# A change to a kernel

A Trainium2 kernel in raw Bass. Each change is traced through the code before it is run; then its result is given, and at the end why.

## The inputs

From the reference program:

~~~python
D_MODEL = 1024
BATCH = 1
SEQ = 256
DEPTH = 2
HEAD_DIM = 64
N_HEADS = D_MODEL // HEAD_DIM
SB_HEADS = N_HEADS // 4
DIL_HEADS = N_HEADS - SB_HEADS
DIL_PATTERNS = ((128, 1), (512, 4), (2048, 16))
DIL_GROUP_HEADS = DIL_HEADS // len(DIL_PATTERNS)
OUT_WIDTH = (SB_HEADS + DIL_GROUP_HEADS) * HEAD_DIM
BLOCK = 128
N_BUCKETS = 32
MAX_DISTANCE = 2048
D_FF = 2816
RWKV_HEAD = 64
RWKV_HEADS = D_MODEL // RWKV_HEAD
D_DECAY_LORA = 64
D_AAA_LORA = 64
D_GATE_LORA = 160
NORM_EPS = 1e-6
GN_EPS = 64e-5
NEG_INF = -1e30
N_EVEN = (DEPTH + 1) // 2
N_ODD = DEPTH // 2
GRID_W = 64
CTX_LEN = 256
Q_BLOCK = 128
ROPE_THETA = 10000.0
EPS = 1e-6
N_MOD = 6
N_BRANCH = 3
CONV_DIM = 512
CONV_WIDTH = 31
MLA_HEADS = 8
MLA_Q_RANK = 384
MLA_KV_RANK = 256
MLA_NOPE = 64
MLA_ROPE = 32
MLA_V = 64
MLA_QK = MLA_NOPE + MLA_ROPE
GQA_HEADS = 8
GQA_KV_HEADS = 2
GQA_HEAD_DIM = 64
GQA_GROUP = GQA_HEADS // GQA_KV_HEADS
FFN_CONV_WIDTH = 3
MLA_SCALE = MLA_QK ** -0.5
def setup_inputs(seed=0):
    out = dict(first_inputs(seed))
    for name, value in second_inputs(seed + 1).items():
        if name != "x":
            out[name + "_2"] = value
    return out
def setup_inputs(seed=0):
    import zlib
    import numpy as np
    out = dict(_drawn_inputs(seed))
    spreads = {}
    factors = {'attn_q_norm': 7.578,
     'attn_k_norm': 7.41,
     'rw_w1': 8.0,
     'rw_w2': 8.0,
     'rw_a1': 3.104,
     'rw_a2': 3.08,
     'rw_kk': 5.546,
     'rw_lnx_g': 2.925,
     'rw_lnx_b': 8.0,
     'ctx_2': 4.494,
     'b_mod_2': 5.698,
     'g_norm1_2': 8.0,
     'g_norm2_2': 3.517,
     'b_gate_2': 8.0,
     'conv_dw_b_2': 8.0,
     'conv_ln_g_2': 8.0,
     'conv_ln_b_2': 8.0,
     'g_q_a_2': 8.0,
     'w_q_b_2': 3.815,
     'g_kv_a_2': 8.0,
     'g_mla_q_2': 8.0,
     'g_mla_k_2': 8.0,
     'g_gqa_q_2': 8.0,
     'g_gqa_k_2': 8.0,
     'ffn_dw_b_2': 8.0}
    for name, (base, spread) in spreads.items():
        noise = np.random.default_rng([zlib.crc32(name.encode()), seed]).standard_normal(out[name].shape)
        drawn = base * np.exp(spread * noise) if base else spread * noise
        out[name] = __import__('jax').numpy.asarray(drawn.astype(out[name].dtype))
    for name, factor in factors.items():
        out[name] = (out[name] * factor).astype(out[name].dtype)
    return out
~~~

## The kernel

This version passes the check below. Parts that the changes do not touch are left out, as marked.

~~~python
from contextlib import ExitStack
import concourse.bass as bass
import concourse.mybir as mybir
import numpy as np
F32 = mybir.dt.float32
F32R = mybir.dt.float32r
BF16 = mybir.dt.bfloat16
ALU = mybir.AluOpType
ACT = mybir.ActivationFunctionType
AX_X = mybir.AxisListType.X
P = 128
D = 1024
KT = D // P
S = 256
# ... lines 15 to 21 left out
SB_HEADS, DIL_HEADS, GROUP = 4, 12, 4
# ... lines 23 to 27 left out
MH, NOPE, ROPE, QK = 8, 64, 32, 96
# ... lines 29 to 38 left out
BLOCKS = 16
# ... lines 40 to 58 left out
SBW = 3 * P
# ... lines 60 to 129 left out
STREAM_H_AT = 29416
ARENA = STREAM_H_AT + KT * S
HALF = TILE // 2
class Link:
    def __init__(self, eng, sem):
        self.eng, self.sem, self.n, self.loop = eng, sem, 0, 0
    def mark(self, ins):
        ins.then_inc(self.sem, 1)
        self.n += 1
    def wait(self):
        self.eng.wait_ge(self.sem, self.loop + self.n)
    def __call__(self, ins):
        self.mark(ins)
        self.wait()
# ... lines 144 to 160 left out
def build(nc, d, out, ffn_tiles, stream_tiles):
    tiles = d["weights"].shape[0]
    ctx = ExitStack()
    with ctx:
        def sb(name, cols, dt=F32, parts=P):
            return ctx.enter_context(nc.sbuf_tensor(name, [parts, cols], dt))
# ... lines 167 to 173 left out
        half_parts = ctx.enter_context(nc.sbuf_tensor("half_parts", [P, 3, 2, HALF], F32R))
# ... lines 175 to 181 left out
        def parts(name, at, *shape):
            return nc.alloc_sbuf_tensor_at(name, [P, *shape], F32R, offset=arena_at + 4 * at)
        act_parts = parts("act_parts", 0, 2, 2, 2 * S)
        stream_high = parts("stream_high", STREAM_H_AT, KT, S)
# ... lines 186 to 191 stand in the diff
            return vec[:, VCOL[name] + i:VCOL[name] + i + 1]
        def C(name, n=P):
            return const[:, CCOL[name]:CCOL[name] + n]
        def carve(at, *shape, parts=P):
            n = int(np.prod(shape))
            v = arena[0:parts, at:at + n]
# ... lines 198 to 214 left out
        bias = carve(18304, DIL_HEADS, SBW)
# ... lines 216 to 219 left out
        one_hot = carve(28544, TOEP, parts=32)
        dmask = carve(28928, TOEP, parts=DIL_HEADS)
        drow = carve(29312, 384, parts=DIL_HEADS)
        rel = carve(29696, DIL_HEADS, parts=32)
# ... lines 224 to 281 left out
        k_m = carve(11752, MH, 2 * S)
        k_g = carve(15848, 2 * S)
        v_m = carve(16360, 2 * NT, MH * HD)
        v_g = carve(18408, 2 * NT, P)
        gates = carve(18920, 24, S)
        q_m = carve(25064, MH, S)
# ... lines 288 to 290 left out
        o_m = carve(29416, 4, S)
        o_g = carve(28136, 4, S)
        branches = carve(5240, KT, S)
        glu = carve(2048, 4, S + TAPS - 1)
        glu_gate = carve(3192, 4, S)
        conv = carve(4216, 4, S)
        sq_g = carve(5240, 5, S)
        stds = carve(6520, 2, S)
        q_sum = carve(8312, 2 * (MH + GH) + 2)
        q_scale = carve(8312 + 2 * (MH + GH) + 2, 2 * (MH + GH))
        std_m = carve(6264, MH, S)
        prob = carve(5240, 2, 2, 512)
        pT = [carve(7288, 2 * NT, S), glu_gate]
        STREAMS = [dict(i=0, x=cx, cond=1, layer=0, slot=0, rope=False, full=True, ready="c_ready", need=0),
                   dict(i=1, x=x[:], cond=0, layer=0, slot=S, rope=True, full=True, ready="x_ready", need=6),
                   dict(i=2, x=cx, cond=1, layer=1, slot=0, rope=False, full=False, ready="c_ready", need=2),
                   dict(i=3, x=x[:], cond=0, layer=1, slot=S, rope=True, full=True, ready="x_ready", need=8)]
        NORMS = {0: 6, 1: 8, 2: 10, 3: 11}
        FULL = {0: 0, 1: 1, 3: 2}
        HEADS = MH + GH
        MM_STREAM, MM_KEYS = 45, 10
# ... lines 312 to 318 stand in the diff
            if t["full"]:
                t["ends"].update({21 + p: 22 + 2 * p for p in range(12)})
            t["mm"] = mm_first
            mm_first += MM_STREAM if t["full"] else MM_KEYS
        loaded = [sem(f"tile_loaded{i}") for i in range(RING)]
        mod_in = [sem(f"mod_loaded{i}") for i in range(2)]
        NAMES = """freed const_loaded x_loaded zero_set act_step dve_step pool_step
            sq_ready ss_ready std_ready h_ready x_ready gate_ready up_ready gate_used act_ready down_done bank_done h_scaled
            mm_ready mm_evac proj_ready bias_in bias_mm bias_row bias_out bias_ready flip_ready flip_used
            v_ready v_evac qk_sq qk_ss qk_std qk_normed sb_z sb_abs sb_log sb_sp sb_cum sb_arg sb_w sb_o merged_ready
            dl_s dl_max dl_e dl_p dl_t dl_pt dl_o out_done
# ... lines 330 to 336 stand in the diff
        block = ctx.enter_context(nc.Block())
        @block.sync
        def _(sp):
            sp.dma_start(x[:], d["x"].rearrange("p (k t) -> p k t", k=KT)).then_inc(s["x_loaded"], 16)
            sp.dma_start(const[:], d["const"]).then_inc(s["const_loaded"], 16)
# ... lines 342 to 357 left out
        def _(pool):
            nc.gpsimd.memset(zero_row[:], 0.0).then_inc(s["zero_set"], 1)
            def ffn(n):
                if n == MOD_FFNS - 1:
                    pool.wait_ge(s["x_ready"], 5 * QUARTERS)
                    pool.dma_start(cx.rearrange("p k t -> p (k t)"), d["ctx"]).then_inc(s["ctx_in"], 16)
                    pool.dma_start(rope, d["rope"]).then_inc(s["ctx_in"], 16)
                if n:
                    pool.wait_ge(s["x_ready"], (0, 2, 3, 5)[n] * QUARTERS)
                for c in range(2):
                    pool.dma_start(cond_row[c], d["cond"][:, c * D:(c + 1) * D].broadcast_to((P, D))).then_inc(s["cond_in"], 16)
                for g in range(MOD_ROUNDS):
                    if g >= 2:
                        pool.wait_ge(s["mod_used"], n * MOD_ROUNDS + g - 1)
# ... lines 372 to 390 left out
            pool.wait_ge(s["mm_evac"], mm0 + 22)
# ... lines 392 to 406 left out
            for p in range(QUARTERS):
                ms = slice(2 * p, 2 * p + 2)
                pool.wait_ge(s["mm_evac"], mm0 + 24 + p)
                nc.gpsimd.tensor_tensor(rw_bonus[:, ms, :], rw_bonus[:, ms, :], rw_g[:, ms, :], ALU.mult).then_inc(s["bonus_gated"], 1)
            ffn(3)
            def gated_channels(t):
                edge = TAPS // 2
                pool.wait_ge(s["mm_evac"], t["mm"] + 11)
                link.mark(nc.gpsimd.memset(glu[:, :, 0:edge], 0.0))
                link.mark(nc.gpsimd.memset(glu[:, :, edge + S:S + 2 * edge], 0.0))
                link.wait()
                nc.gpsimd.tensor_tensor(glu[:, :, edge:edge + S], glu[:, :, edge:edge + S], glu_gate, ALU.mult).then_inc(s["glu_gated"], 1)
# ... lines 419 to 422 left out
        def _(pe):
# ... lines 424 to 434 left out
            def pairs(count, kt, rhs, h_need=None):
                for p in range(count):
                    if mm_n[0] >= 4:
                        pe.wait_ge(s["mm_evac"], mm_n[0] - 3)
                    for m in range(2):
                        for k in range(kt):
                            if h_need is not None and p == m == 0 and k % 2 == 0:
                                pe.wait_ge(s["h_ready"], QUARTERS * (h_need - 1) + k // 2 + 1)
                            mm = pe.matmul(ps[:, mm_n[0] % 4, m * S:(m + 1) * S], w.take(), rhs(k),
                                           start=(k == 0), stop=(k == kt - 1))
                            w.used(mm)
                    mm.then_inc(s["mm_ready"], 1)
                    mm_n[0] += 1
            def project_out(kt, rhs):
                for p in range(4):
                    for m in range(2):
                        for k in range(kt):
                            mm = pe.matmul(ps[:, p, m * S:(m + 1) * S], w.take(), rhs(k), start=(k == 0), stop=(k == kt - 1))
                            w.used(mm)
                    mm.then_inc(s["proj_ready"], 1)
            def ffn(n, h_need):
# ... lines 456 to 462 left out
                def arrived(t, i, half):
                    pe.wait_ge(s["w_low"], 2 * (u0 + t) + half + 1 + 12 * i)
# ... lines 465 to 478 left out
                def first_gate():
                    for m in range(2):
                        pe.wait_ge(s["w_high"], 2 * u0 + m + 1)
                        into = ps[:, 0, m * S:(m + 1) * S]
                        part = lambda which, k: w_parts[:, t0 % 2, which, (m * KT + k) * P:(m * KT + k + 1) * P]
                        for k in range(KT):
                            if m == 0 and k % 2 == 0:
                                warm(3, 1 if k else 5 if n >= 4 else 4)
                                pe.wait_ge(s["h_high"], QUARTERS * n + k // 2 + 1)
# ... lines 488 to 869 left out
            halves = [0]
            def split_block():
                opens = w.n % (BLOCKS // 2) == 0
                if opens:
                    pe.wait_ge(s["half_low"], halves[0] + 1)
                    w.pending = w.pending or w.n % BLOCKS == 0
                    halves[0] += 1
                b = w.n % (BLOCKS // 2) * P
                w.n += 1
                high, low = [half_parts[:, (halves[0] - 1) % 3, part, b:b + P] for part in range(2)]
                return high, low, opens
            def three(into, pairs_of_parts, opens, start, stop):
                for n, (stationary, moving) in enumerate(pairs_of_parts):
                    mm = pe.matmul(into, stationary, moving, start=start and n == 0, stop=stop and n == 2, skip_group_check=True)
                    if n == 0:
                        w.used(mm)
                    if n == 1 and opens:
                        mm.then_inc(s["half_used"], 1)
                return mm
            def split_one(blocks):
                pe.wait_ge(s["mm_evac"], mm_n[0] - 3)
                for m in blocks:
                    for k in range(KT):
                        high, low, opens = split_block()
                        xh, xl = stream_high[:, k, :], stream_low[:, k, :]
# ... lines 895 to 900 left out
            def split_opening(i):
                for m in range(2):
                    into = ps[:, mm_n[0] % 4, m * S:(m + 1) * S]
# ... lines 904 to 912 left out
                    for k, (high, low, opens) in enumerate(blocks):
                        mm = pe.matmul(into, low, stream_high[:, k, :], start=False, stop=False, skip_group_check=True)
                        if opens:
                            mm.then_inc(s["half_used"], 1)
                    for k, (high, low, opens) in enumerate(blocks):
                        if m == 0 and k % 2 == 0:
                            pe.wait_ge(s["stream_h_low"], QUARTERS * i + k // 2 + 1)
                        mm = pe.matmul(into, high, stream_low[:, k, :], start=False, stop=(k == KT - 1), skip_group_check=True)
                mm.then_inc(s["mm_ready"], 1)
                mm_n[0] += 1
            def stream(t):
# ... lines 924 to 933 left out
                pe.wait_ge(s["mm_evac"], mm_n[0] - 3)
                wv = [split_block() for _ in range(KT)]
                for tt in range(NT):
                    for k, (high, low, opens) in enumerate(wv):
                        xh, xl = [v[:, k, tt * P:(tt + 1) * P] for v in (stream_high, stream_low)]
                        mm = three(ps[:, mm_n[0] % 4, tt * S:tt * S + P], ((xh, high), (xl, high), (xh, low)), opens and tt == 0, k == 0, k == KT - 1)
                mm.then_inc(s["mm_ready"], 1)
# ... lines 941 to 944 left out
                pe.wait_ge(s["in_sq"], i + 1)
# ... lines 946 to 955 left out
                pe.matmul(ps[:, 7, 0:S], C("head_ones"), sq_g[:, 4, :], start=True, stop=True).then_inc(s["in_ss"], 1)
# ... lines 957 to 962 left out
                pe.wait_ge(s["in_normed"], 2 * i + 1)
                for p in range(MH // 2):
                    pe.wait_ge(s["mm_evac"], mm_n[0] - 3)
# ... lines 966 to 971 left out
                    mm.then_inc(s["mm_ready"], 1)
                    mm_n[0] += 1
                pe.wait_ge(s["mm_evac"], mm_n[0] - 2)
                for k in range(2):
                    wv = w.take(4)
                    for tt in range(NT):
                        mm = pe.matmul(ps[:, (mm_n[0] + tt) % 4, :], kva[:, k, tt * P:(tt + 1) * P], wv, start=(k == 0), stop=(k == 1))
                        w.used(mm)
                        if k == 1:
                            mm.then_inc(s["mm_ready"], 1)
# ... lines 982 to 1003 left out
                if t["rope"]:
# ... lines 1005 to 1010 left out
                    pe.wait_ge(s["in_normed"], 2 * i + 2)
# ... lines 1012 to 1025 left out
                pe.wait_ge(s["mm_evac"], mm_n[0])
# ... lines 1027 to 1048 left out
                def weigh(j):
                    _, _, b, half = head(j)
                    pe.wait_ge(s["at_pt"], base + j + 1)
                    if j == MH:
                        pe.wait_ge(s["at_out"], 2 * n + 1)
                    o = ps[half * HD:(half + 1) * HD, 6 + b // 2, (b % 2) * S:(b % 2 + 1) * S]
                    for c in range(keys // P):
                        v = v_m[:, c, j * HD:(j + 1) * HD] if j < MH else v_g[:, c, half * HD:(half + 1) * HD]
# ... lines 1057 to 1064 left out
                    if j:
                        weigh(j - 1)
                    if j < HEADS:
                        turn(j)
                pe.wait_ge(s["glu_in"], 4 * (n + 1))
# ... lines 1070 to 1086 stand in the diff
            pe.wait_ge(s["const_loaded"], 32)
            norm(0)
            ffn(0, 1)
            norm(1)
            attention(2)
# ... lines 1092 to 1099 left out
            left = {1: ("c_ready", 2 * QUARTERS), 2: ("x_ready", 8 * QUARTERS), 3: ("mk_std", 3)}
# ... lines 1101 to 1107 left out
        def _(actv):
# ... lines 1109 to 1111 left out
            def norm(n, src, need):
                count = need[1]
                for p in range(QUARTERS):
                    if need[0] in (s["x_ready"], s["c_ready"]):
# ... lines 1116 to 1120 left out
                a(std[:, 0, 0:S], ps[:, 4, 0:S], ACT.Sqrt, bias=NORM_EPS, scale=1.0 / D).then_inc(s["std_ready"], 1)
# ... lines 1122 to 1127 left out
            def splitter(n):
                t0 = ffn_tiles[n]
                def high(t, i=0):
# ... lines 1131 to 1134 left out
                    for cols in (slice(0, TILE // 2), slice(TILE // 2, TILE)):
                        a(w_parts[:, to, 0, cols], ring[:, at, cols], ACT.Copy).then_inc(s["w_high"], 1)
# ... lines 1137 to 1139 left out
                def begin(h_need):
                    for q in range(QUARTERS):
                        actv.wait_ge(s["h_ready"], QUARTERS * (h_need - 1) + q + 1)
                        a(h_parts[:, 0, 2 * q:2 * q + 2, :], h[:, 2 * q:2 * q + 2, :], ACT.Copy).then_inc(s["h_high"], 1)
                    high(1)
                return high, high_first, begin
            def ffn(n, h_need):
                base = n * FPAIRS
                high, _, begin = splitter(n)
                def step(j, buf, i, t, tiles=3, first=False):
# ... lines 1150 to 1152 left out
                    a(silu_g[:, buf, :], ps[:, 2 * buf, :], ACT.Silu).then_inc(s["gate_used"], 1)
# ... lines 1154 to 1157 left out
                actv.wait_ge(s["cond_in"], 32 * (n + 1))
                a(cond_row[0], cond_row[0], ACT.Silu)
                a(cond_row[1], cond_row[1], ACT.Silu).then_inc(s["cond_ready"], 1)
# ... lines 1161 to 1165 left out
            def copy_pairs(dsts, func=ACT.Copy):
                for dst in dsts:
                    actv.wait_ge(s["mm_ready"], mm_n[0] + 1)
                    a(dst, ps[:, mm_n[0] % 4, :].rearrange("p (m t) -> p m t", m=2), func).then_inc(s["mm_evac"], 1)
                    mm_n[0] += 1
            def attention():
                for p in range(8):
                    if p >= 2:
                        actv.wait_ge(s["mm_ready"], p + 1)
                        a(sq_pair[:, p - 2, :], ps[:, p % 4, :], ACT.Square).then_inc(s["qk_sq"], 1)
                    copy_pairs([qk[:, 2 * p:2 * p + 2, :]])
                for g in range(2):
                    for p in ((0, 1, 2, 3), (4, 5))[g]:
# ... lines 1179 to 1181 left out
                        a(std[:, p % 2, :], ps[:, p % 4, :], ACT.Sqrt, bias=NORM_EPS, scale=1.0 / HD).then_inc(s["qk_std"], 1)
                    actv.wait_ge(s["v_ready"], g + 1)
                    a(val[:, :, 512 * g:512 * g + 512], ps[:, 4 + 2 * g:6 + 2 * g, :], ACT.Copy).then_inc(s["v_evac"], 1)
# ... lines 1185 to 1188 left out
                a(z_log, z_abs, ACT.Ln, bias=1.0).then_inc(s["sb_log"], 1)
                def take_biases(banks):
                    for b in banks:
# ... lines 1192 to 1194 left out
                        a(bias[:, 2 * b:2 * b + 2, 0:P], rows[:, :, P:S], ACT.Copy).then_inc(s["flip_used"], 1)
# ... lines 1196 to 1206 left out
                for j in range(GROUP):
# ... lines 1208 to 1213 left out
                    a(probT[:, j % 2], ps[:, b:b + 3, 0:SBW], ACT.Copy).then_inc(s["dl_pt"], 1)
            def rwkv(h_need):
                mm0 = mm_n[0]
                def evac(dst, func, bias=0.0, last=True, rows=P, m=None, incs=1):
                    actv.wait_ge(s["mm_ready"], mm_n[0] + 1)
# ... lines 1219 to 1221 left out
                    if last:
                        ins.then_inc(s["mm_evac"], incs)
# ... lines 1224 to 1305 left out
                a(y[:, 4:8, P:S], ps[:, 1, :].rearrange("p (m t) -> p m t", m=4), ACT.Copy).then_inc(s["rw_ys2"], 1)
# ... lines 1307 to 1311 left out
                a(root16, ps[0:RW_HEADS, 4, 0:S], ACT.Sqrt, bias=GN_EPS, scale=1.0 / HD).then_inc(s["rw_sqrt"], 1)
                for p in range(1, 4):
                    evac(rw_g[:, 2 * p:2 * p + 2, :], ACT.Copy)
            def conv_ffn(n, t):
                base, at = n * FPAIRS, (n - 4) * FPAIRS
                high, _, _ = splitter(n)
                def step(j, buf, i, t, first=False):
                    def side_out(side, need, done):
                        actv.wait_ge(s[need], base + j + 1)
                        a(gp[buf][:, 2 * side:2 * side + 2, 1:S + 1], ps[:, 2 * buf + side, :].rearrange("p (m t) -> p m t", m=2),
                          ACT.Copy).then_inc(s[done], 1)
                    if not first:
                        actv.wait_ge(s["conv_done"], 4 * (at + j - 1))
                    side_out(0, "gate_ready", "gate_used")
                    high(t, i)
                    actv.wait_ge(s["conv_done"], 4 * (at + j) + 2)
                    if not first:
                        actv.wait_ge(s["act_ready"], base + j - 1)
                    a(silu_g[:, buf, :], tc[buf][:, 0:2, :].rearrange("p m t -> p (m t)"), ACT.Silu).then_inc(s["silu_ready"], 1)
# ... lines 1331 to 1345 left out
            halves = [0]
            def high_halves(t, upto):
                while halves[0] < t["half"] + upto:
                    u = halves[0]
                    tile, half = divmod(t["halves"][u - t["half"]], 2)
                    tile += stream_tiles[t["i"]]
                    actv.wait_ge(loaded[tile % RING], 16 * (tile // RING + 1))
                    if u >= 3:
                        actv.wait_ge(s["half_used"], u - 1)
                    a(half_parts[:, u % 3, 0, :], ring[:, tile % RING, half * HALF:(half + 1) * HALF], ACT.Copy).then_inc(s["half_high"], 1)
                    halves[0] += 1
# ... lines 1357 to 1360 left out
            def stream(t):
                i, full, slot, l = t["i"], t["full"], t["slot"], t["layer"]
                def evac(dst, func=ACT.Copy, bias=0.0, last=True, rows=slice(0, P), cols=slice(0, 512), fold=2, square=None, squared=None, gain=None):
                    ahead(t)
                    actv.wait_ge(s["mm_ready"], mm_n[0] + 1)
# ... lines 1366 to 1376 left out
                    if last:
                        ins.then_inc(s["mm_evac"], 1)
# ... lines 1379 to 1385 left out
                actv.wait_ge(s["mm_ready"], mm_n[0] + 1)
                a(k_m[NOPE:QK, :, slot:slot + S], ps[NOPE:QK, mm_n[0] % 4, S:2 * S].unsqueeze(1).broadcast_to((ROPE, MH, S)), ACT.Copy)\
                    .then_inc(s["mm_evac"], 1)
# ... lines 1389 to 1396 left out
                actv.wait_ge(s["mm_ready"], mm_n[0] + 1)
                a(v_g[:, slot // P:slot // P + NT, :], ps[:, mm_n[0] % 4, :].rearrange("p (m t) -> p m t", m=2)[:, :, 0:P], ACT.Copy)\
                    .then_inc(s["mm_evac"], 1)
# ... lines 1400 to 1405 left out
                actv.wait_ge(s["in_ss"], i + 1)
                root = lambda dst, src, n: a(dst, src, ACT.Sqrt, bias=NORM_EPS, scale=1.0 / n)
                root(stds[:, 0, :], ps[:, 4, 0:S], KVR)
                root(stds[:, 1, :], ps[:, 7, 0:S], HD).then_inc(s["in_std"], 1)
# ... lines 1410 to 1429 left out
                actv.wait_ge(s["mm_evac"], mm_n[0])
# ... lines 1431 to 1435 left out
                actv.wait_ge(s["in_normed"], 2 * i + 2)
                actv.wait_ge(s["mk_ss"], i + 1)
                root(std_flat, sums, QK).then_inc(s["mk_std"], 1)
                if full:
                    merge_gates(2, 10)
                    actv.wait_ge(s["glu_gated"], n + 1)
# ... lines 1442 to 1444 left out
                def exponentials(j):
# ... lines 1446 to 1448 left out
                    for tt in range(NT):
                        ins = a(prob[:, j % 2, tt, 0:keys], ps[:, 2 * (j % 2) + tt, 0:keys], ACT.Exp, bias=nmax[:, j % 2, tt:tt + 1],
# ... lines 1451 to 1453 left out
                for j in range(HEADS):
                    if j + 1 < HEADS:
                        exponentials(j + 1)
                    actv.wait_ge(s["at_t"], base + j + 1)
                    if j >= 2:
# ... lines 1459 to 1470 stand in the diff
                conv_ffn(4 + n, t)
            def high_first(n, sem, count):
                splitter(n)[1](sem, count)
            actv.wait_ge(s["const_loaded"], 32)
# ... lines 1475 to 1479 left out
            high_first(1, s["merged_ready"], 1)
# ... lines 1481 to 1490 left out
            for t in STREAMS:
                high_halves(t, 2)
                if t["i"] in (0, 1, 2):
                    actv.wait_ge(*((s["x_ready"], 6 * QUARTERS), (s["c_ready"], 2 * QUARTERS), (s["x_ready"], 8 * QUARTERS))[t["i"]])
                norm(NORMS[t["i"]], t["x"], (s[t["ready"]], t["need"]) if t["need"] else (s["ctx_in"], 32))
                shifted_high(NORMS[t["i"]], t["layer"], t["cond"], 0, stream_high, "stream_h_high")
                stream(t)
        @block.vector
        def _(dve):
            link = Link(dve, s["dve_step"])
            tt, ts, stt = nc.vector.tensor_tensor, nc.vector.tensor_scalar, nc.vector.scalar_tensor_tensor
# ... lines 1502 to 1508 left out
            def splitter(n):
# ... lines 1510 to 1512 left out
                def low(t, i=0):
                    at, to = (t0 + t) % RING, (t0 + t) % 2
                    for half in range(2):
                        cols = slice(half * TILE // 2, (half + 1) * TILE // 2)
                        dve.wait_ge(s["w_high"], 2 * (u0 + t) + half + 1 + 12 * i)
                        minus(w_parts[:, to, 1, cols], ring[:, at, cols], w_parts[:, to, 0, cols]).then_inc(s["w_low"], 1)
                def begin():
                    for q in range(QUARTERS):
                        ks = slice(2 * q, 2 * q + 2)
                        dve.wait_ge(s["h_high"], QUARTERS * n + q + 1)
                        minus(h_parts[:, 1, ks, :], h[:, ks, :], h_parts[:, 0, ks, :]).then_inc(s["h_low"], 1)
                    low(1)
                def activation(j, buf, gate, up, first):
                    whole = act[:, buf].rearrange("p r t -> p (r t)")
# ... lines 1527 to 1530 left out
                    minus(act_parts[:, buf, 1, :], whole, act_parts[:, buf, 0, :]).then_inc(s["act_ready"], 1)
                return low, begin, activation
            def first_low(n):
                splitter(n)[0](0)
# ... lines 1535 to 1541 left out
            def ffn(n, then=None):
                base = n * FPAIRS
                low, begin, activation = splitter(n)
                def modulate_tile(i, half, q):
                    if q == 0:
                        dve.wait_ge(mod_in[half], 16 * (n * MOD_ROUNDS // 2 + i))
                        if half == 1:
                            dve.wait_ge(s["mod_used"], n * MOD_ROUNDS + 2 * i - 1)
# ... lines 1550 to 1553 left out
                    if q == MOD_GROUP - 1:
                        ins.then_inc(s["mod_used"], 1)
                def step(j, buf, i, t, first=False, mod=False):
                    opens = first and t == 1
# ... lines 1558 to 1574 left out
                dve.wait_ge(s["cond_ready"], n + 1)
                rounds, before = (FPAIRS - 1) // 2 - 1, link.n
                with dve.Fori(1, rounds + 1) as i:
# ... lines 1578 to 1580 left out
                    dve.wait_ge(s["mod_used"], n * MOD_ROUNDS + 2 * i)
                    at = VCOL["mod"] + 4 * MOD_GROUP * (n * MOD_ROUNDS // 2 + i - 1)
                    sums = vec[:, bass.ds(at, 4 * MOD_GROUP)]
                    tt(sums, sums, mod_part.rearrange("p m c -> p (m c)"), ALU.add).then_inc(s["mod_done"], 1)
                    dve.wait_ge(s["mod_done"], n * MOD_ROUNDS // 2 + i)
# ... lines 1586 to 1590 left out
                for b in range(4):
# ... lines 1592 to 1596 left out
                    stt(out=xb, in0=ps[:, 4 + b, :], scalar=0.5, in1=xb, op0=ALU.mult, op1=ALU.add).then_inc(s["x_ready"], 1)
            def add_projection(n):
                for p in range(4):
                    dve.wait_ge(s["proj_ready"], 4 * n + p + 1)
                    xb = x[:, 2 * p:2 * p + 2, :].rearrange("p m t -> p (m t)")
                    tt(xb, xb, ps[:, p, :], ALU.add).then_inc(s["x_ready"], 1)
            def distance_bias():
                dve.wait_ge(s["bias_mm"], 1)
                dve.wait_ge(s["bias_in"], 64)
                tt(drow[:, 0:TOEP], ps[0:DIL_HEADS, 7, 0:TOEP], dmask, ALU.add).then_inc(s["bias_row"], 1)
            def attention(mm0):
# ... lines 1608 to 1610 left out
                for p in range(6):
# ... lines 1612 to 1614 left out
                    dve.wait_ge(s["mm_evac"], 3 + p)
# ... lines 1616 to 1624 left out
                link.wait()
# ... lines 1626 to 1655 left out
                nc.vector.tensor_copy(flat(merged[:, 2:4, :]), ps[:, 7, :]).then_inc(s["merged_ready"], 1)
                first_low(1)
                add_projection(0)
            def rwkv(mm0):
# ... lines 1660 to 1663 left out
                parts = lambda v, n: v.rearrange("p (n t) -> p n t", n=n)
# ... lines 1665 to 1832 left out
            def conv_ffn(n, t):
# ... lines 1834 to 1838 left out
                low, _, activation = splitter(n)
                def step(j, buf, i, t, first=False):
# ... lines 1841 to 1856 left out
                    opens = first and t == 1
# ... lines 1858 to 1862 left out
                    dve.wait_ge(s["silu_ready"], at + j + 1)
                    dve.wait_ge(s["conv_done"], 4 * (at + j) + 4)
# ... lines 1865 to 1890 left out
            halves = [0]
            def lows(t, upto):
                while halves[0] < t["half"] + upto:
                    u = halves[0]
                    tile, half = divmod(t["halves"][u - t["half"]], 2)
                    dve.wait_ge(s["half_high"], u + 1)
                    stt(out=half_parts[:, u % 3, 1, :], in0=ring[:, (stream_tiles[t["i"]] + tile) % RING, half * HALF:(half + 1) * HALF], scalar=1.0,
                        in1=half_parts[:, u % 3, 0, :], op0=ALU.mult, op1=ALU.subtract).then_inc(s["half_low"], 1)
                    halves[0] += 1
# ... lines 1900 to 1902 left out
            def stream(t, mm):
# ... lines 1904 to 1907 left out
                if full:
                    dve.wait_ge(s["in_ss"], i + 1)
# ... lines 1910 to 1912 left out
                dve.wait_ge(s["in_std"], i + 1)
# ... lines 1914 to 1917 left out
                ins.then_inc(s["in_normed"], 1)
# ... lines 1919 to 1921 left out
                scale(key, V("g_gqa_k", l), stds[:, 1, :]).then_inc(s["in_normed"], 1)
                qf, kf = flat(q_m[0:QK]), k_m[0:QK, :, slot:slot + S]
                def depthwise_conv(blocks, taps=range(TAPS)):
                    for tap in taps:
                        for b in blocks:
# ... lines 1927 to 1932 left out
                            if tap == TAPS - 1:
                                ins.then_inc(s["glu_in"], 1)
                            else:
                                link.mark(ins)
                if full:
                    n = FULL[i]
                    dve.wait_ge(s["glu_gated"], n + 1)
# ... lines 1940 to 1960 left out
                def scale_keys():
                    link.wait()
                    scale(kf, V("g_mla_k", l)[0:QK], std_m[0:QK]).then_inc(s["mk_normed"], 1)
# ... lines 1964 to 1974 left out
                else:
# ... lines 1976 to 1979 left out
                    tt(sq[0:QK], fold(ps[0:QK, 4:8, :]), over(sin_m, QK, MH), ALU.mult).then_inc(s["rot_used"], 1)
                    key_reciprocals(range(4, MH))
                    scale_keys()
                    lows(t, 35)
                    link(tt(q_m[0:QK], q_m[0:QK], over(cos_m, QK, MH), ALU.mult))
                    lows(t, 36)
                    dve.wait_ge(s["rot_m_done"], 3 * l + 2)
                    link.mark(tt(sq_g[:, 0:4, :], fold(ps[:, 4:6, :]), over(sin_g, P, 4), ALU.mult))
                    tt(sq_g[:, 4, :], ps[:, 6, 0:S], sin_g, ALU.mult).then_inc(s["rot_used"], 1)
                    lows(t, 37)
                    dve.wait_ge(s["rot_used"], 2 * l + 1)
                    link(tt(qf, qf, flat(sq[0:QK]), ALU.add))
                    lows(t, 38)
                    link.mark(tt(q_g, q_g, over(cos_g, P, 4), ALU.mult))
                    link(tt(key, key, cos_g, ALU.mult))
                    lows(t, 39)
                    dve.wait_ge(s["rot_m_done"], 3 * l + 3)
                    link.mark(tt(sq[0:QK], fold(ps[0:QK, 4:8, :]), over(sin_m, QK, MH), ALU.mult))
                    lows(t, 40)
                    dve.wait_ge(s["mk_normed"], i + 1)
                    link(tt(kf, kf, over(cos_m, QK, MH), ALU.mult))
                    lows(t, 41)
                    dve.wait_ge(s["rot_used"], 2 * l + 2)
                    tt(flat(q_g), flat(q_g), flat(sq_g[:, 0:4, :]), ALU.add)
                    tt(key, key, sq_g[:, 4, :], ALU.add)
                    lows(t, 42)
                    tt(kf, kf, sq[0:QK], ALU.add)
                    lows(t, 44)
                nc.vector.memset(rden, 0.0).then_inc(s["roped"], 1)
                keys, base = slot + S, HEADS * n
                def row_max(j):
                    dve.wait_ge(s["at_s"], base + j + 1)
                    if j >= 2:
                        dve.wait_ge(s["at_e"], base + j - 1)
# ... lines 2014 to 2019 stand in the diff
                    link(nc.vector.reciprocal(rden[:, j % 2, :], rden[:, j % 2, :]))
                    for q in range(NT):
                        ins = ts(prob[:, j % 2, q, 0:keys], prob[:, j % 2, q, 0:keys], rden[:, j % 2, q:q + 1], None, ALU.mult)
                    ins.then_inc(s["at_p"], 1)
                    if j + 1 < HEADS:
                        row_max(j + 1)
                    if t["rope"] and j < MH:
                        depthwise_conv((0, 1, 2), range(23 + j, 24 + j))
                    elif t["rope"]:
# ... lines 2029 to 2034 stand in the diff
                dve.wait_ge(s["glu_sum"], n + 1)
                for b in range(4):
# ... lines 2037 to 2042 stand in the diff
                        dve.wait_ge(s["mm_ready"], at + 1)
# ... lines 2044 to 2065 stand in the diff
                        ins = stt(out=xb, in0=ps[:, p, m * S:(m + 1) * S], scalar=mod[l][:, 16 + 2 * p + m, t["cond"]:t["cond"] + 1], in1=xb,
                                  op0=ALU.mult, op1=ALU.add)
                    ins.then_inc(s[t["ready"]], 1)
                mod_norm(NORMS[i] + 1, t["x"], "g_norm2", l, t["cond"], 1)
                conv_ffn(4 + n, t)
            dve.wait_ge(s["const_loaded"], 32)
            norm(0, x, lambda k: V("ffn_norm", k))
            first_low(0)
            ffn(0)
            norm(1, x, lambda k: V("mix_norm", k))
            attention(0)
            norm(2, x, lambda k: V("ffn_norm", KT + k))
            ffn(1, then=lambda: first_low(2))
            norm(3, x, lambda k: V("ffn_norm", 2 * KT + k))
            ffn(2)
            rwkv(8)
            norm(5, x, lambda k: V("ffn_norm", 3 * KT + k))
            ffn(3, then=lambda: lows(STREAMS[0], 2))
            dve.wait_ge(s["ctx_in"], 32)
# ... lines 2085 to 2104 left out
    cuts, at = {}, 0
# ... lines 2106 to 2146 left out
    for l, full in ((0, True), (0, True), (1, False), (1, True)):
# ... lines 2148 to 2194 left out
~~~

## The check

Each version is built for the chip and then run in the instruction-level simulator with its race detector on. The run must end, and the outputs must be finite and agree with the reference within bounds. A version can fail by a data race, a semaphore race, a deadlock, NaN or inf, wrong values, a read of memory that it has not written, or a refusal by the build. The simulator fills memory that was never written with NaN and refuses most reads of bytes that still belong to an earlier tile.

## Change 1, to the kernel above

~~~diff
--- before.py
+++ after.py
@@ -186,6 +186,10 @@
         stream_low = nc.alloc_sbuf_tensor_at("stream_low", [P, KT, S], F32R, offset=h_at)
         w_parts = parts("w_parts", SPLIT_AT, 2, 2, TILE)
         h_parts = parts("h_parts", SPLIT_AT + 4 * TILE, 2, KT, S)
+        latent_parts = [parts("latent_high", 25064, 4, S), parts("latent_low", 26088, 4, S)]
+        grouped_parts = [parts("grouped_high", 2048, 4, S), parts("grouped_low", 3072, 4, S)]
+        conv_parts = [parts("conv_high", 20968, 4, S), parts("conv_low", 21992, 4, S)]
+        branch_parts = [parts("branch_high", 27112, KT, S), parts("branch_low", STREAM_H_AT, KT, S)]
         ps = ctx.enter_context(nc.psum_tensor("ps", [P, 8, 512], F32))
         scratch = nc.dram_tensor("toeplitz_rows", [DIL_HEADS, 384], F32, kind="Internal")
         def V(name, i=0):
@@ -312,7 +316,7 @@
         mm_first = 8 + 27
         halves_first = 0
         for t in STREAMS:
-            t["halves"] = [*range(20), *range(25, 49)] if t["full"] else [*range(5)]
+            t["halves"] = [*range(20), *range(25, 69)] if t["full"] else [*range(5)]
             t["half"] = halves_first
             halves_first += len(t["halves"])
             t["ends"] = dict(enumerate((2, 4, 6, 8, 10, 11, 12, 14, 16, 18, 20) if t["full"] else (2, 3, 4, 5)))
@@ -330,7 +334,7 @@
             kept_h mix_ready rw_pow rw_decay rw_factor rw_factors rw_sq rw_ss rw_sqrt rw_inverse rw_spread rw_r_out rw_rk rw_bs bonus_sum bonus_done
             bonus_biased rw_turn rw_turned rw_v_turned rwA rwA_copied rwA_masked am_ready inv_B inv_Bs inv_C inv_T top_B top_Bs top_C top_T rw_x rw_xs rw_u rw_us rw_y rw_s rw_ys rw_ys2 rw_s0
             gn_sum gn_mean gn_sq bonus_gated y_ready
-            ctx_in c_ready cond_in cond_ready mod_used mod_done w_high w_low h_high h_low half_high half_low half_used stream_h_high stream_h_low up_used conv_done silu_ready in_sq in_ss in_std in_normed glu_gated glu_in glu_sum glu_sq glu_ss glu_std glu_norm glu_out
+            ctx_in c_ready cond_in cond_ready mod_used mod_done w_high w_low h_high h_low half_high half_low half_used stream_h_high stream_h_low up_used conv_done silu_ready in_sq in_ss in_std in_normed glu_gated glu_in glu_sum glu_sq glu_ss glu_std glu_norm part_high part_low branch_sum
             mq_sq mq_ss q_summed mk_sq mk_ss mk_std mk_normed rot_m_done rot_used roped at_s at_max at_e at_p at_t at_pt at_o at_out""".split()
         sems = {n: sem(n) for n in NAMES}
         s = sems
@@ -1070,17 +1074,34 @@
                 for k in range(4):
                     mm = pe.matmul(ps[:, 4, 0:S], C("ones"), conv[:, k, :], start=(k == 0), stop=(k == 3))
                 mm.then_inc(s["glu_sum"], 1)
-                pairs(4, 4, lambda k: o_m[:, k, :])
+                def branch(number, moving):
+                    pe.wait_ge(s["part_low"], 7 * n + number)
+                    for p in range(4):
+                        pe.wait_ge(s["mm_evac"], mm_n[0] - 3)
+                        for m in range(2):
+                            for k in range(4):
+                                high, low, opens = split_block()
+                                xh, xl = moving[0][:, k, :], moving[1][:, k, :]
+                                mm = three(ps[:, mm_n[0] % 4, m * S:(m + 1) * S], ((high, xh), (high, xl), (low, xh)), opens, k == 0, k == 3)
+                        mm.then_inc(s["mm_ready"], 1)
+                        mm_n[0] += 1
+                branch(1, latent_parts)
                 pe.wait_ge(s["glu_sq"], n + 1)
                 for k in range(4):
                     mm = pe.matmul(ps[:, 5, 0:S], C("ones"), sq[:, k, :], start=(k == 0), stop=(k == 3))
                 mm.then_inc(s["glu_ss"], 1)
-                pe.wait_ge(s["at_out"], 2 * n + 2)
-                pairs(4, 4, lambda k: o_g[:, k, :])
-                pe.wait_ge(s["glu_out"], n + 1)
-                pairs(4, 4, lambda k: conv[:, k, :])
-                pe.wait_ge(s["merged_ready"], 2 + n)
-                project_out(KT, lambda k: branches[:, k, :])
+                branch(2, grouped_parts)
+                branch(3, conv_parts)
+                pe.wait_ge(s["mm_evac"], mm_n[0])
+                for p in range(4):
+                    for m in range(2):
+                        for k in range(KT):
+                            if p == m == 0 and k % 2 == 0:
+                                pe.wait_ge(s["part_low"], 7 * n + 4 + k // 2)
+                            high, low, opens = split_block()
+                            xh, xl = [v[:, k, :] for v in branch_parts]
+                            mm = three(ps[:, p, m * S:(m + 1) * S], ((high, xh), (high, xl), (low, xh)), opens, k == 0, k == KT - 1)
+                    mm.then_inc(s["proj_ready"], 1)
                 w.skip()
                 norm(NORMS[i] + 1)
                 ffn(4 + n, NORMS[i] + 2)
@@ -1459,12 +1480,26 @@
                         actv.wait_ge(s["at_o"], base + j - 1)
                     a(pT[j % 2][:, 0:keys // P, :].rearrange("p c t -> p (c t)"), ps[:, 4:4 + keys // S, :].rearrange("p b t -> p (b t)"), ACT.Copy)\
                         .then_inc(s["at_pt"], 1)
+                    if j == MH + 1:
+                        actv.wait_ge(s["at_out"], 2 * n + 1)
+                        a(latent_parts[0][:], o_m, ACT.Copy).then_inc(s["part_high"], 1)
+                actv.wait_ge(s["at_out"], 2 * n + 2)
+                a(grouped_parts[0][:], o_g, ACT.Copy).then_inc(s["part_high"], 1)
+                high_halves(t, 50)
                 actv.wait_ge(s["glu_ss"], n + 1)
                 root(std[:, 0, 0:S], ps[:, 5, 0:S], CONV).then_inc(s["glu_std"], 1)
+                high_halves(t, 52)
                 actv.wait_ge(s["glu_norm"], n + 1)
                 for k in range(4):
-                    ins = a(conv[:, k, :], conv[:, k, :], ACT.Silu, bias=V("conv_ln_b", 4 * l + k))
-                ins.then_inc(s["glu_out"], 1)
+                    link.mark(a(conv[:, k, :], conv[:, k, :], ACT.Silu, bias=V("conv_ln_b", 4 * l + k)))
+                link.wait()
+                a(conv_parts[0][:], conv, ACT.Copy).then_inc(s["part_high"], 1)
+                high_halves(t, 55)
+                for p in range(4):
+                    high_halves(t, min(56 + p, 58))
+                    actv.wait_ge(s["branch_sum"], 4 * n + p + 1)
+                    a(branch_parts[0][:, 2 * p:2 * p + 2, :], branches[:, 2 * p:2 * p + 2, :], ACT.Copy).then_inc(s["part_high"], 1)
+                high_halves(t, 64)
                 mm_n[0] += 12
                 splitter(4 + n)[1](s["merged_ready"], 2 + n)
                 norm(NORMS[i] + 1, t["x"], (s[t["ready"]], t["need"] + 1))
@@ -2014,6 +2049,10 @@
                     link(nc.vector.tensor_reduce(nmax[:, j % 2, :], ps[:, 2 * (j % 2):2 * (j % 2) + 2, 0:keys], AX_X, ALU.max))
                     stt(out=nmax[:, j % 2, :], in0=nmax[:, j % 2, :], scalar=-1.0, in1=q_scale[:, 2 * j:2 * j + 2], op0=ALU.mult, op1=ALU.mult)\
                         .then_inc(s["at_max"], 1)
+                def low_part(number, into, whole, ms=slice(0, 4)):
+                    dve.wait_ge(s["part_high"], 7 * n + number)
+                    stt(out=into[1][:, ms, :], in0=whole[:, ms, :], scalar=1.0, in1=into[0][:, ms, :], op0=ALU.mult, op1=ALU.subtract)\
+                        .then_inc(s["part_low"], 1)
                 row_max(0)
                 for j in range(HEADS):
                     dve.wait_ge(s["at_e"], base + j + 1)
@@ -2029,6 +2068,10 @@
                         depthwise_conv((3,), range(4 * (j - MH), min(4 * (j - MH) + 4, TAPS)))
                     else:
                         depthwise_conv((3,), range(2 * j, min(2 * j + 2, TAPS)))
+                    if j == 2:
+                        lows(t, 46)
+                    if j == MH + 2:
+                        low_part(1, latent_parts, o_m)
                     if j in (MH, HEADS - 1):
                         dve.wait_ge(s["at_o"], base + (MH if j == MH else HEADS))
                         nc.vector.tensor_copy(flat(o_m if j == MH else o_g), ps[:, 6:8, :].rearrange("p b t -> p (b t)")).then_inc(s["at_out"], 1)
@@ -2037,6 +2080,9 @@
                     link.mark(stt(out=conv[:, b, :], in0=ps[:, 4, 0:S], scalar=-1.0 / CONV, in1=conv[:, b, :], op0=ALU.mult, op1=ALU.add))
                 link.wait()
                 tt(flat(sq[:, 0:4, :]), flat(conv), flat(conv), ALU.mult).then_inc(s["glu_sq"], 1)
+                low_part(2, grouped_parts, o_g)
+                lows(t, 47)
+                pair_of = lambda p: slice(2 * p, 2 * p + 2)
                 for at_b, b in enumerate((1, 2, 0)):
                     for p in range(4):
                         at = mm + 33 + 4 * at_b + p
@@ -2044,22 +2090,32 @@
                         g, o = flat(gates[:, 8 * b + 2 * p:8 * b + 2 * p + 2, :]), flat(branches[:, 2 * p:2 * p + 2, :])
                         if at_b == 0:
                             tt(o, ps[:, at % 4, :], g, ALU.mult).then_inc(s["mm_evac"], 1)
-                            continue
-                        tt(g, ps[:, at % 4, :], g, ALU.mult).then_inc(s["mm_evac"], 1)
-                        dve.wait_ge(s["mm_evac"], at + 1)
-                        if at_b == 2:
-                            link.wait()
-                        link.mark(tt(o, o, g, ALU.add))
+                        else:
+                            tt(g, ps[:, at % 4, :], g, ALU.mult).then_inc(s["mm_evac"], 1)
+                            dve.wait_ge(s["mm_evac"], at + 1)
+                            if at_b == 1:
+                                link.mark(tt(o, o, g, ALU.add))
+                            else:
+                                link.wait()
+                                tt(o, o, g, ALU.add).then_inc(s["branch_sum"], 1)
+                        if at_b == 2 and p:
+                            low_part(3 + p, branch_parts, branches, pair_of(p - 1))
+                        if at_b < 2 or p < 3:
+                            lows(t, 48 + 4 * at_b + p)
+                        if at_b == 1 and p == 2:
+                            low_part(3, conv_parts, conv)
                     if at_b == 0:
                         dve.wait_ge(s["glu_std"], n + 1)
                         link(nc.vector.reciprocal(rstd[:, 0, 0:S], std[:, 0, 0:S]))
                         for c in range(4):
                             ins = scale(conv[:, c, :], V("conv_ln_g", 4 * l + c), rstd[:, 0, 0:S])
                         ins.then_inc(s["glu_norm"], 1)
-                link.wait()
+                low_part(7, branch_parts, branches, pair_of(3))
                 nc.vector.memset(rden, 0.0).then_inc(s["merged_ready"], 1)
-                first_low(4 + n)
                 for p in range(4):
+                    lows(t, min(60 + 2 * p, 64))
+                    if p == 3:
+                        first_low(4 + n)
                     dve.wait_ge(s["proj_ready"], 4 * (2 + n) + p + 1)
                     for m in range(2):
                         xb = t["x"][:, 2 * p + m, :]
~~~

### Trace

1. Hunks in order.
- Allocation: F32R aliases in the arena (words): latent 25064/26088, grouped 2048/3072, conv 20968/21992, branch 27112/29416.
- `t["halves"]`: a full stream goes from 44 to 64 halves.
- Names: `glu_out` goes; `part_high`, `part_low`, `branch_sum` come.
- PE: the three `pairs` calls and `project_out` become three-term split products; waits on `at_out`, `glu_out` and `merged_ready` go.
- ACT: high copies of o_m, o_g, conv and branches, plus `high_halves` up to 64.
- DVE: `low_part`, `lows` 46 to 64, `branch_sum`, and a later `first_low`.

2. Half count. Each branch takes 4·2·4 = 32 blocks, 4 halves; the projection takes 4·2·8 = 64 blocks, 8 halves. 12+8 = 20, and `range(25, 69)` adds 20 to the old 24. Locals 44-47 are branch 1, 48-51 branch 2, 52-55 branch 3, 56-63 the projection. Block order p, m, k matches the removed calls. The last half id is 68, in tile 34; `w.skip()` handles the remainder as before.

3. Do the aliases hit live data?
- Latent 25064-27112 is exactly q_m. ACT writes after `at_out` 2n+1, which DVE gives after `at_o` base+MH, so weigh(7) and the earlier latent scores are finished; matmuls complete in program order by the Trainium skill's TensorE page.
- Grouped 2048-4096 covers glu (2048-3192) and part of glu_gate, which is also `pT[1]`. ACT writes after `at_out` 2n+2: weigh(15) has read pT[1], and DVE's last taps precede that copy in its FIFO.
- Conv 20968-23016 is gates 8..15, the b=1 group. DVE reads that group in the at_b=0 pass, before `glu_norm`; ACT waits for `glu_norm`.
- Branch high 27112-29160 covers o_g (28136-29160) and 1024 words before it, whose carve is in an omitted line. o_g is read by ACT's grouped copy and by `low_part(2)`, both before `branch_sum`.
- Branch low 29416-31464 covers o_m, last read by `low_part(1)`, and stream_high, whose matmuls end before mm 33.
No conflict appears in printed lines.

4. Does w_parts, filled by `high_first` while PE still projects, meet branch_parts? SPLIT_AT is in an omitted line. w_parts takes 4·2048 = 8192 words. The caches k_m to v_g (11752-18920) must survive, and 18920+8192 = 27112 is exactly where branch_high begins, so the chosen offsets fit that placement. h_parts would follow at 27112, but it is filled after `h_scaled` of the norm that follows the projection's residual add. Nothing printed contradicts this; the offset itself is not shown.

5. Can DVE's `lows(t, 46)` at j=2 starve? It needs `half_high` for locals 44 and 45. The first printed ACT call past 44 is `high_halves(t, 50)`, after the attention loop. ACT's `ahead(t)` runs at each evacuation, and its body is omitted. `ends` gives 44 at pair 32, and streams open with `high_halves(t, 2)`; a lead of two halves, clipped by the list length, would reach 46 with the longer list. Half 45 waits for PE to open 43, in pair 32, fed by `lows(t, 44)` before `roped`. The deciding body is hidden, so this stays a risk, not a finding.

6. Attention additions. ACT at j=9 waits `at_out` 2n+1, which DVE gives at j=8 after weigh(7); that needs only `at_pt` 8, already given. DVE `low_part(1)` at j=10 needs `part_high` 7n+1 from ACT's j=9. No cycle.

7. Branch pipeline. Half u needs PE to have opened u-2 (`half_used`, u-1).
- ACT `high_halves(t, 50)` makes 46-49. PE opens 44 and 45 (low 46), then 46 after `lows(t, 47)`.
- at_b=0: p=0 evacuates mm 33 and lows 48, so 47 opens and 49 can be made; p=2 reaches low 50. p=3 needs high 50, from `high_halves(t, 52)` after `glu_ss`. PE gives `glu_ss` after branch 1, needing `glu_sq`, issued earlier by DVE. Half 50 needs 48 opened: mm 37 with `part_low` 7n+2 and low 49, both present. Half 51 needs 49 opened, with low 50 present. Closes.
- at_b=1: p=1 needs high 52, made after ACT's conv copy, which follows `glu_norm`. It needs 50 opened, with low 51 done. p=2 gives `part_low` 7n+3; p=3 needs high 54, so 52 opened, so branch 3 begun: available. Had `low_part(3)` come after p=3's `lows`, it would hang; it comes at p=2.
- at_b=2: p=0 gives `branch_sum` before `lows(t, 56)`; ACT makes 55 when 53 is open (mm 42, low 54). p=1 waits `part_high` 7n+4, then low 57: half 56 needs 54 open, mm 43 with evacuation 40 done. p=2 needs half 57, so 55 open, with low 56 done. p=3 asks no lows. Closes.

8. Projection. PE waits for all evacuations, so banks 0-3 are drained. `part_low` 7n+4..7n+7 matches DVE calls 3+p for p=1..3, then 7. Lows 57 and 58 feed p=0. DVE then lows 60 (halves 58, 59, needing 56 and 57 open), 62 after `proj_ready` 1, 64 after `proj_ready` 2. Half 63 needs 61 open, the end of p=2's predecessor group (58+2, 61 belongs to p=2).
Correction: p=2 uses 60 and 61, so `lows(t, 64)` is called while DVE awaits p=2, and PE can open 60 and 61 on low 62. It closes. `first_low` at p=3 follows ACT's `high_halves(t, 64)` and `merged_ready`, already given.

9. Counters. `part_high` is raised only by ACT and `part_low` only by DVE, seven per full stream: 1, 2, 3, then 4-7; n is 0, 1, 2. `branch_sum` rises 4 per stream. Each `three` raises `w.used` on its first matmul, `half_used` on its second, `mm_ready` on its last. The next stream's `high_halves(t, 2)` starts at the enlarged `t["half"]`, and PE's counter agrees.

10. Same-engine reads. The Trainium skill's VectorE page says DRAIN does not protect a read-after-write. DVE reads of branches in `low_part` follow `part_high`, itself behind `branch_sum`. At at_b=2 `link.wait()` covers o and `mm_evac` covers g. ACT's conv copy follows `link.wait()`; its `link` is defined in omitted lines, but `act_step` exists.

11. Operands and PSUM. The low parts repeat the form used in `lows`: F32 minus F32R into F32R, SBUF only, start partition 0. Start flags clear a bank only at each m's first k; the Trainium skill's PSUM page says the clear removes bits, not data, so the finished m=0 half survives. The products are high·high, high·low and low·high.

12. Weighing. No printed line yields a fault. The riskiest access is branch_high over o_g, closed by `branch_sum` following `low_part(2)`. Remaining risk is the hidden `ahead` lead for halves 44 and 45, which would hang, and the hidden SPLIT_AT. Forecast: the version passes.

Verdict before the run: it passes the check (chance of passing: 77 in 100).

### Result

The version passed the check. It also gave the right result on a Trainium2 chip.

## Why change 1 passed

A near version read memory that it had not written, or went out of bounds:

~~~text
RuntimeError: Attempt to read data for sbuf tensor conv_high_58 (id: 25) accessed memory that's potentially conflicting with
  - branch_high_60 (line 183, 
~~~

From that version to this one:

~~~diff
--- before.py
+++ after.py
@@ -189,6 +189,6 @@
         latent_parts = [parts("latent_high", 25064, 4, S), parts("latent_low", 26088, 4, S)]
         grouped_parts = [parts("grouped_high", 2048, 4, S), parts("grouped_low", 3072, 4, S)]
-        conv_parts = [parts("conv_high", 27112, 4, S), parts("conv_low", 30440, 4, S)]
-        branch_parts = [parts("branch_high", 27112, KT, S), parts("branch_low", 2048, KT, S)]
+        conv_parts = [parts("conv_high", 20968, 4, S), parts("conv_low", 21992, 4, S)]
+        branch_parts = [parts("branch_high", 27112, KT, S), parts("branch_low", STREAM_H_AT, KT, S)]
         ps = ctx.enter_context(nc.psum_tensor("ps", [P, 8, 512], F32))
         scratch = nc.dram_tensor("toeplitz_rows", [DIL_HEADS, 384], F32, kind="Internal")
~~~

The easiest break is the conv parts against the branch parts. ACT writes the first pair of `branch_parts[0]` once `branch_sum` reaches 4n+1. DVE gives that after evacuating only mm 41, the first pair of branch 3. PE may still have to read `conv_parts` for mm 42 and 43, and has not begun mm 44. No wait orders ACT's copy after the last of those reads; mm 44 needs half 55, whose low part DVE makes in `lows(t, 56)`, after that increment.

The near version put `conv_high` at 27112, the same start as `branch_high`. The first copy, 2 x 256 = 512 words, replaced conv blocks k = 0 and 1. The message names exactly this pair: a read of `conv_high_58` conflicting with `branch_high_60`.

Here `conv_parts` lie at 20968 to 23016 and the branch parts at 27112 to 29160 and 29416 to 31464, so they are disjoint. The conv place is gates 8 to 15, which the order `(1, 2, 0)` reads first. ACT waits for `glu_norm`, which DVE gives after that pass. `branch_low` moves from the grouped place onto the dead `o_m` and `stream_high`.

The deciding rule comes from code and message: bytes may be reused only after their last reader.

The trace in hindsight. The forecast was right. Step 3 decided it: conv on gates 8 to 15, released by `glu_norm`, recounts correctly. It did not set `conv_parts` against `branch_parts`, the overlap that broke the near version; step 12 ranked `o_g` riskiest instead.

Step 9 is false: "Each `three` raises" ... "`mm_ready` on its last". The code raises `mm_ready` once per pair, after both m loops, and the projection raises `proj_ready`; `half_used` rises only where `opens`. Step 8's "the end of p=2's predecessor group" is false: half 61 belongs to p=2, as that step itself corrects.

Steps 4 and 5 rested on left-out lines (`SPLIT_AT`, `ahead`); the pass settles both doubts in the simulator, and the chip gave the right result.

To carry over. When a staged product gets high and low buffers aliased into one arena, compare each buffer's last PE read with the first write of the next stage's buffer, since a per-pair semaphore such as `branch_sum` fires while later pairs still read.
